# Longer ramp of dense expert blocks before the main loop, partly on native fp32 matmuls over a rebuilt activation tile, with pool lifetimes and staging buffers moved to suit

A Trainium2 kernel in Tile, reviewed for correctness before it was run.

## The reference

~~~python
import math
import jax, jax.numpy as jnp
from jax import lax
import numpy as np
D_MODEL = 1024
BATCH = 1
SEQ = 512
DEPTH = 1
D_MIX = D_MODEL
W_CONF = D_MIX // 4
W_POOL = D_MIX // 4
W_SCONV = D_MIX // 4
W_ATTN = D_MIX - W_CONF - W_POOL - W_SCONV
CONF_WIDTH = 31
POOL_WINDOWS = (2, 4, 8, 16)
POOL_GROUP = W_POOL // len(POOL_WINDOWS)
SCONV_WIDTH = 3
ATTN_HEAD_DIM = 64
ATTN_HEADS = W_ATTN // ATTN_HEAD_DIM
ATTN_BLOCK = 128
SPLIT_SIZES = (W_CONF, W_CONF, W_POOL, W_SCONV, W_SCONV, W_SCONV, W_ATTN, W_ATTN, W_ATTN)
D_IN = sum(SPLIT_SIZES)
PEER_HEADS = 8
PEER_NKEYS = 128
PEER_EXPERTS = PEER_NKEYS * PEER_NKEYS
PEER_DKEY = 256
PEER_TOPK = 16
PEER_CHUNK = 128
DEEPNORM_ALPHA = (2 * DEPTH) ** 0.25
DEEPNORM_BETA = (8 * DEPTH) ** -0.25
LN_EPS = 1e-5
kernel_name = "hybrid_headgroup_peer_deepnorm"
def layer_norm(x, g, b):
    xf = x.astype(jnp.float32)
    mu = jnp.mean(xf, axis=-1, keepdims=True)
    xc = xf - mu
    var = jnp.mean(xc * xc, axis=-1, keepdims=True)
    return (xc * lax.rsqrt(var + LN_EPS) * g + b).astype(x.dtype)
def depthwise_causal_conv(x, w):
    k_width, ch = w.shape
    return lax.conv_general_dilated(
        x, w[:, None, :].astype(x.dtype), window_strides=(1,), padding=[(k_width - 1, 0)],
        dimension_numbers=("NWC", "WIO", "NWC"), feature_group_count=ch)
def conformer_conv(a_val, a_gate, conv_w, conv_b, norm_g, norm_b):
    u = a_val * jax.nn.sigmoid(a_gate)
    h = depthwise_causal_conv(u, conv_w) + conv_b
    return jax.nn.silu(layer_norm(h, norm_g, norm_b))
def multiscale_pool(p, pool_w, pool_scale):
    bn, s, _ = p.shape
    groups = p.reshape(bn, s, len(POOL_WINDOWS), POOL_GROUP)
    t = jnp.arange(s)
    outs = []
    for g, win in enumerate(POOL_WINDOWS):
        xg = groups[:, :, g, :].astype(jnp.float32)
        cs = jnp.cumsum(xg, axis=1)
        prev = jnp.pad(cs, ((0, 0), (win, 0), (0, 0)))[:, :s]
        count = jnp.minimum(t + 1, win).astype(jnp.float32)
        outs.append((cs - prev) / count[None, :, None] - xg)
    pooled = jnp.stack(outs, axis=2).astype(p.dtype)
    mixed = jnp.einsum("bsgc,gce->bsge", pooled, pool_w)
    return mixed.reshape(bn, s, W_POOL) * pool_scale
def stick_breaking_attention(q, k, v):
    bn, s, _ = q.shape
    nb = s // ATTN_BLOCK
    def heads(a):
        return a.reshape(bn, s, ATTN_HEADS, ATTN_HEAD_DIM).transpose(0, 2, 1, 3)
    q, k, v = heads(q), heads(k), heads(v)
    q_blocks = q.reshape(bn, ATTN_HEADS, nb, ATTN_BLOCK, ATTN_HEAD_DIM).transpose(2, 0, 1, 3, 4)
    k_pos = jnp.arange(s)
    scale = ATTN_HEAD_DIM ** -0.5
    def block(args):
        q_blk, blk = args
        z = jnp.einsum("bhqd,bhkd->bhqk", q_blk, k).astype(jnp.float32) * scale
        q_pos = blk * ATTN_BLOCK + jnp.arange(ATTN_BLOCK)
        causal = k_pos[None, :] < q_pos[:, None]
        log_stay = jnp.where(causal, jax.nn.log_sigmoid(-z), 0.0)
        cum = jnp.cumsum(log_stay, axis=-1)
        log_w = jax.nn.log_sigmoid(z) + (cum[..., -1:] - cum)
        w = jnp.where(causal, jnp.exp(log_w), 0.0)
        return jnp.einsum("bhqk,bhkd->bhqd", w.astype(v.dtype), v)
    out = lax.map(block, (q_blocks, jnp.arange(nb)))
    return out.transpose(1, 0, 3, 2, 4).reshape(bn, s, W_ATTN)
def token_mix(x, w_in, conv_a_w, conv_a_b, norm_a_g, norm_a_b, pool_w, pool_scale, conv_c_w, w_out):
    proj = jnp.einsum("bsd,de->bse", x, w_in)
    split_points = [int(i) for i in np.cumsum(SPLIT_SIZES)[:-1]]
    a_val, a_gate, p_in, c_h, c_gate_b, c_gate_c, q, k, v = jnp.split(proj, split_points, axis=-1)
    y_a = conformer_conv(a_val, a_gate, conv_a_w, conv_a_b, norm_a_g, norm_a_b)
    y_b = multiscale_pool(p_in, pool_w, pool_scale)
    y_c = c_gate_b * depthwise_causal_conv(c_gate_c * c_h, conv_c_w)
    y_d = stick_breaking_attention(q, k, v)
    y = jnp.concatenate([y_a, y_b, y_c, y_d], axis=-1)
    return jnp.einsum("bse,ed->bsd", y, w_out)
def peer_ffn(x, wq, sub_keys, u_tab, v_tab):
    bn, s, d = x.shape
    t = bn * s
    xf = x.reshape(t, d)
    q = (xf @ wq).reshape(t, PEER_HEADS, 2, PEER_DKEY // 2)
    scores = jnp.einsum("thpc,hpnc->thpn", q, sub_keys).astype(jnp.float32)
    s_top, i_top = lax.top_k(scores, PEER_TOPK)
    cand_s = (s_top[:, :, 0, :, None] + s_top[:, :, 1, None, :]).reshape(t, PEER_HEADS, PEER_TOPK * PEER_TOPK)
    cand_i = (i_top[:, :, 0, :, None] * PEER_NKEYS + i_top[:, :, 1, None, :]).reshape(t, PEER_HEADS, PEER_TOPK * PEER_TOPK)
    best_s, best_pos = lax.top_k(cand_s, PEER_TOPK)
    expert_idx = jnp.take_along_axis(cand_i, best_pos, axis=-1)
    gates = jax.nn.softmax(best_s, axis=-1)
    n_chunks = t // PEER_CHUNK
    def chunk(args):
        xc, ec, gc = args
        u = jnp.take(u_tab, ec, axis=0)
        act = jax.nn.gelu(jnp.einsum("cd,chkd->chk", xc, u).astype(jnp.float32)) * gc
        vv = jnp.take(v_tab, ec, axis=0)
        return jnp.einsum("chk,chkd->cd", act.astype(vv.dtype), vv)
    out = lax.map(chunk, (xf.reshape(n_chunks, PEER_CHUNK, d),
                          expert_idx.reshape(n_chunks, PEER_CHUNK, PEER_HEADS, PEER_TOPK),
                          gates.reshape(n_chunks, PEER_CHUNK, PEER_HEADS, PEER_TOPK)))
    return out.reshape(bn, s, d).astype(x.dtype)
def setup_inputs(seed: int = 0) -> dict:
    key = jax.random.key(seed)
    ks = jax.random.split(key, 20)
    L = DEPTH
    def nrm(k, shape, scale):
        return jax.random.normal(k, shape, jnp.float32) * scale
    return {
        "x": nrm(ks[0], (BATCH, SEQ, D_MODEL), 1.0),
        "w_in": nrm(ks[1], (L, D_MODEL, D_IN), D_MODEL ** -0.5),
        "conv_a_w": nrm(ks[2], (L, CONF_WIDTH, W_CONF), CONF_WIDTH ** -0.5),
        "conv_a_b": nrm(ks[3], (L, W_CONF), 0.02),
        "norm_a_g": 1.0 + nrm(ks[4], (L, W_CONF), 0.02),
        "norm_a_b": nrm(ks[5], (L, W_CONF), 0.02),
        "pool_w": nrm(ks[6], (L, len(POOL_WINDOWS), POOL_GROUP, POOL_GROUP), POOL_GROUP ** -0.5),
        "pool_scale": 1.0 + nrm(ks[7], (L, W_POOL), 0.02),
        "conv_c_w": nrm(ks[8], (L, SCONV_WIDTH, W_SCONV), SCONV_WIDTH ** -0.5),
        "w_out": nrm(ks[9], (L, D_MIX, D_MODEL), D_MIX ** -0.5 * DEEPNORM_BETA),
        "ln1_g": 1.0 + nrm(ks[10], (L, D_MODEL), 0.02),
        "ln1_b": nrm(ks[11], (L, D_MODEL), 0.02),
        "peer_wq": nrm(ks[12], (L, D_MODEL, PEER_HEADS * PEER_DKEY), D_MODEL ** -0.5),
        "peer_keys": nrm(ks[13], (L, PEER_HEADS, 2, PEER_NKEYS, PEER_DKEY // 2), (PEER_DKEY // 2) ** -0.5),
        "peer_u": nrm(ks[14], (L, PEER_EXPERTS, D_MODEL), D_MODEL ** -0.5),
        "peer_v": nrm(ks[15], (L, PEER_EXPERTS, D_MODEL), PEER_HEADS ** -0.5 * DEEPNORM_BETA),
        "ln2_g": 1.0 + nrm(ks[16], (L, D_MODEL), 0.02),
        "ln2_b": nrm(ks[17], (L, D_MODEL), 0.02),
    }
def reference(x, w_in, conv_a_w, conv_a_b, norm_a_g, norm_a_b, pool_w, pool_scale, conv_c_w, w_out,
              ln1_g, ln1_b, peer_wq, peer_keys, peer_u, peer_v, ln2_g, ln2_b):
    for l in range(DEPTH):
        m = token_mix(x, w_in[l], conv_a_w[l], conv_a_b[l], norm_a_g[l], norm_a_b[l],
                      pool_w[l], pool_scale[l], conv_c_w[l], w_out[l])
        x = layer_norm(DEEPNORM_ALPHA * x + m, ln1_g[l], ln1_b[l])
        f = peer_ffn(x, peer_wq[l], peer_keys[l], peer_u[l], peer_v[l])
        x = layer_norm(DEEPNORM_ALPHA * x + f, ln2_g[l], ln2_b[l])
    return x
_first_inputs = setup_inputs
def setup_inputs(seed=0):
    import zlib
    import numpy as np
    out = dict(_first_inputs(seed))
    spreads = {}
    factors = {'conv_a_b': 6.54,
     'norm_a_g': 8.0,
     'norm_a_b': 8.0,
     'pool_scale': 7.699,
     'ln2_g': 2.855,
     'ln2_b': 2.874}
    for name, (base, spread) in spreads.items():
        noise = np.random.default_rng([zlib.crc32(name.encode()), seed]).standard_normal(out[name].shape)
        drawn = base * np.exp(spread * noise) if base else spread * noise
        out[name] = __import__('jax').numpy.asarray(drawn.astype(out[name].dtype))
    for name, factor in factors.items():
        out[name] = (out[name] * factor).astype(out[name].dtype)
    return out
_narrow_inputs = setup_inputs
def setup_inputs(seed=0):
    out = dict(_narrow_inputs(seed))
    wider = {'norm_a_g': 4.25, 'norm_a_b': 3.93, 'pool_scale': 3.59, 'ln2_g': 3.21, 'ln2_b': 3.21}
    for name, times in wider.items():
        mean = out[name].mean()
        out[name] = (mean + times * (out[name] - mean)).astype(out[name].dtype)
    return out
_drawn_inputs = setup_inputs
def setup_inputs(seed=0):
    import zlib
    import numpy as np
    out = dict(_drawn_inputs(seed))
    spreads = {}
    factors = {}
    for name, (base, spread) in spreads.items():
        noise = np.random.default_rng([zlib.crc32(name.encode()), seed]).standard_normal(out[name].shape)
        drawn = base * np.exp(spread * noise) if base else spread * noise
        out[name] = __import__('jax').numpy.asarray(drawn.astype(out[name].dtype))
    for name, factor in factors.items():
        out[name] = (out[name] * factor).astype(out[name].dtype)
    return out
~~~

## The kernel before

This version passed the check below.

Parts that the change does not touch are left out, as marked.

~~~python
from collections import deque
from contextlib import ExitStack
import numpy as np
import concourse.bass as bass
import concourse.tile as tile
from concourse import mybir
from concourse._compat import with_exitstack
F32 = mybir.dt.float32
FR = mybir.dt.float32r
F16 = mybir.dt.float16
BF = mybir.dt.bfloat16
I32 = mybir.dt.int32
U32 = mybir.dt.uint32
AF = mybir.ActivationFunctionType
OP = mybir.AluOpType
AX = mybir.AxisListType
PSUM = bass.MemoryType.PSUM
ALPHA = 2.0 ** 0.25
EPS = 1e-5
NEG = -1e30
T = 512
D = 1024
NI = 128
NB = T // 128
NH = 8
TOPK = 16
WINDOWS = (2, 4, 8, 16)
ROWLEN = [TOPK // (a + 1) for a in range(TOPK)]
START = np.concatenate([[0], np.cumsum(ROWLEN)[:-1]]).astype(np.float32)
NCAND = int(sum(ROWLEN))
ROWGROUPS = []
for _a in range(TOPK):
    if ROWGROUPS and ROWGROUPS[-1][2] == ROWLEN[_a]:
        ROWGROUPS[-1][1] += 1
    else:
        ROWGROUPS.append([_a, 1, ROWLEN[_a]])
SPT = 256
NU = SPT // 128
ND = T - SPT
GSCALE = 4096.0
SG = 32
TG = 512 // SG
NG = ND // TG
NQ = NI // SG
RB = 56
RAMP = 16
RSLOT = 16
GDOTS = 0
RFILL = 3
TFILL = (20, 12, 4, 2, 4)
NWARM = 11
GA = 3
NGAT = 9
EH = 16
NRAW = 3
GWIN = ((14, 31), (38, 62), (70, 94))
QUOTA = ((14, 5), (31, 3.5))
GLAST = 3
NATV = 31
BUNCH = 8
def constants():
    p = np.arange(128)
    ident = np.eye(128, dtype=np.float32)
    ntri = -(p[:, None] >= p[None, :]).astype(np.float32)
    mneg = (p[:, None] >= p[None, :]).astype(np.float32) * np.float32(NEG)
# ... lines 66 to 84 left out
CST, WHERE = constants()
NCS = WHERE["start"][0]
@with_exitstack
def hybrid_kernel(ctx, tc, cst, xT, x, w_in, conv_a, vec_a, pool_w, conv_c, w_out, ln,
# ... lines 89 to 92 left out
    const = ctx.enter_context(tc.tile_pool(name="const", bufs=1))
    wts = ctx.enter_context(tc.tile_pool(name="wts", bufs=1))
    xtp = ctx.enter_context(tc.tile_pool(name="xtp", bufs=1))
    psw = ctx.enter_context(tc.tile_pool(name="psw", bufs=2, space=PSUM))
    dram = ctx.enter_context(tc.tile_pool(name="dram", bufs=1, space=bass.MemoryType.DRAM))
    def copy_act(o, i, scale=1.0):
        return act.activation(o, i, AF.Copy, scale=scale)
    def sub(o, a, b, eng=dve):
        eng.tensor_tensor(out=o, in0=a, in1=b, op=OP.subtract)
    def split(raw, hi, lo, eng=dve):
        copy_act(hi, raw)
        sub(lo, raw, hi.bitcast(F32), eng)
    def load_raw(src):
        raw = wts.tile([128, 8, 128], F32, name="wraw", bufs=NRAW)
        sp.dma_start(raw, src)
        return raw
    def split_w(raw, eng=dve, where=wts, bufs=2):
        hi = where.tile([128, 8, 128], FR, name="whi", bufs=bufs)
        lo = where.tile([128, 8, 128], FR, name="wlo", bufs=bufs)
        split(raw, hi, lo, eng)
        return hi, lo
    def three_pass(ps, lhs, rhs, start, stop):
        (lh, ll), (rh, rl) = lhs, rhs
        pe.matmul(ps, lh, rh, start=start, stop=False)
        pe.matmul(ps, lh, rl, start=False, stop=False)
        pe.matmul(ps, ll, rh, start=False, stop=stop)
    def mm8(ps, w, xs, cols, ks=range(8)):
        for k in ks:
            three_pass(ps, (w[0][:, k, :], w[1][:, k, :]), (xs[0][:, k, cols], xs[1][:, k, cols]), k == 0, k == 7)
    ident = const.tile([128, 128], F32, name="ident")
    iota = const.tile([128, 128, 4], F16, name="iota")
    eps = const.tile([128, 1], F32, name="eps")
    one = const.tile([128, 1], F32, name="one")
    startc = const.tile([128, TOPK, TOPK], F16, name="startc")
    rankc = const.tile([128, TOPK, TOPK], F16, name="rankc")
    dstart = const.tile([128, TOPK], F32, name="dstart")
    i1T = const.tile([128, ND], F16, name="i1T")
    i2T = const.tile([128, ND], F16, name="i2T")
    gTh = const.tile([128, ND], F16, name="gTh")
    gTl = const.tile([128, ND], F16, name="gTl")
    x1Td = tuple(xtp.tile([128, 8, ND], FR, name=n) for n in ("x1Tdh", "x1Tdl"))
    x1s = [xtp.tile([128, D], F32, name=f"x1s{i}") for i in range(NU)]
    x1d = dram.tile([128, NB, D], F32, name="x1d")
    qctx = ctx.enter_context(ExitStack())
    qsp = qctx.enter_context(tc.tile_pool(name="qsp", bufs=2, side="right"))
    x1Ts = tuple(qsp.tile([128, 8, SPT], FR, name=n, bufs=1) for n in ("x1Tsh", "x1Tsl"))
    x1T = (x1Ts, x1Td)
    with ExitStack() as fctx:
        mx = fctx.enter_context(tc.tile_pool(name="mx", bufs=1))
        mixps = fctx.enter_context(ExitStack())
        fps = mixps.enter_context(tc.tile_pool(name="mps", bufs=1, space=PSUM))
        xh = mx.tile([128, 8, T], FR, name="bigh")
        xl = mx.tile([128, 8, T], FR, name="bigl")
        order = [2, 0, 12, 14, 16, 17, 3, 1, 13, 15, 4, 5, 10, 6, 11, 7, 8, 9]
        raws, splits = {}, {}
        def fetch(i):
            if i < len(order):
                raws[i] = load_raw(w_in[order[i]])
        def ready(i, eng=pool):
            if i in raws:
                splits[i] = split_w(raws.pop(i), eng)
        def ready_halves(i, eng):
            raw = raws.pop(i)
            splits[i] = [wts.tile([128, 8, 128], FR, name=n, bufs=2) for n in ("whi", "wlo")]
            for k in (slice(0, 4), slice(4, 8)):
                split(raw[:, k], *(t[:, k] for t in splits[i]), eng)
        xr = mx.tile([128, 8, T], F32, name="wo")
# ... lines 160 to 163 left out
        zero = mx.tile([128, T], BF, name="sp", bufs=1)
        dve.memset(zero, 0.0)
        wps = psw.tile([128, T], F32, name="w")
# ... lines 167 to 179 left out
        cva = mx.tile([128, 2, 31], F32, name="cva")
        sp.dma_start(cva, conv_a)
        va = mx.tile([128, 4, 2], F32, name="va")
        sp.dma_start(va, vec_a)
        cs = mx.tile([128, NCS], F32, name="cs")
        sp.dma_start(cs, cst[:, :NCS])
        cs2 = mx.tile([128, CST.shape[1] - NCS], F32, name="ab", bufs=1)
        sp.dma_start(cs2, cst[:, NCS:])
        cvc = mx.tile([128, 2, 3], F32, name="cvc")
        sp.dma_start(cvc, conv_c)
        pw = mx.tile([128, 2, 128], F32, name="pw")
        pool.memset(pw, 0.0)
        for g in range(4):
            h = 64 * (g % 2)
            sp.dma_start(pw[h:h + 64, g // 2, h:h + 64], pool_w[g])
        def cut(name):
            o, n = WHERE[name]
            return cs[:, o:o + n] if o < NCS else cs2[:, o - NCS:o - NCS + n]
        dve.memset(eps, EPS)
        dve.memset(one, 1.0)
        dve.tensor_copy(ident, cut("ident"))
        identb = mx.tile([128, 128], BF, name="identb")
        dve.tensor_copy(identb, cut("ident"))
        mneg = mx.tile([128, 128], BF, name="mneg")
        dve.tensor_copy(mneg, cut("mneg"))
        dve.tensor_copy(iota.rearrange("p a b -> p (a b)"), cut("iota"))
        dve.tensor_copy(startc.rearrange("p a b -> p (a b)"), cut("start"))
        dve.tensor_copy(rankc.rearrange("p a b -> p (a b)"), cut("rank"))
        dve.tensor_copy(dstart, cut("dstart"))
        ntri, nones, meanm = cut("ntri"), cut("nones"), cut("mean")
        tri = [mx.tile([128, 128], FR, name=n) for n in ("trir", "onesr")]
        for t, a in zip(tri, (ntri, nones)):
            dve.tensor_copy(t, a)
        icnt = cut("icnt").rearrange("p (c t) -> p c t", c=2)
        fills = deque()
        def soon(n, h):
            fills.insert(n, lambda: attn_p(h))
        def fill(n):
            for _ in range(n):
                if fills:
                    fills.popleft()()
        step = [0]
        begun = {}
        def begin(i):
            last = i == len(order) - 1
            ps = psw.tile([128, T], F32, name="w") if last else fps.tile([128, T], F32, name="b", bufs=3)
            mm8(ps, splits.pop(i), (xh, xl), slice(0, T))
# ... lines 227 to 238 left out
        qT = mx.tile([128, 2, T], F32, name="qT")
        kvh = mx.tile([128, 4 * 2 * T + 64], F32, name="kvh")
# ... lines 241 to 245 left out
        def put_v(n, c):
            vT = mx.tile([128, T], F32, name="sg", bufs=2)
            project(n, lambda ps: copy_act(vT, ps))
            return vT
        def turn_v(c, vT):
            ps = psw.tile([128, NB, 128], F32, name="w")
# ... lines 252 to 254 left out
        OFF = [0, 512, 1024, 896]
        NK = [512, 384, 256, 128]
        att = {}
        def attn_z(h):
            c, hp = divmod(h, 2)
            rows = slice(64 * hp, 64 * hp + 64)
            z = fps.tile([128, 3 * 512], F32, name="z", bufs=1)
# ... lines 262 to 267 left out
            ab = mx.tile([128, 1280], F32, name="ab", bufs=1)
# ... lines 269 to 272 left out
        def attn_p(h):
            z, ab = att[h]
            s = mx.tile([128, 1280], F32, name="sp", bufs=1)
            dve.scalar_tensor_tensor(s, z[:, :1280], 0.0, ab, op0=OP.max, op1=OP.add)
            hi = mx.tile([128, 1280 - 128], FR, name="sh", bufs=1)
            lo = mx.tile([128, 1280 - 128], FR, name="ab", bufs=1)
# ... lines 279 to 284 left out
        def attn_s(h):
# ... lines 286 to 296 left out
            w = mx.tile([128, 1280], F32, name="ab", bufs=1)
            act.activation(w, z[:, :1280], AF.Exp)
            att[h] = w
        def attn_o(h):
# ... lines 301 to 303 left out
            if hp == 0:
                att["av"] = psw.tile([128, T], F32, name="w")
# ... lines 306 to 313 left out
        ua = mx.tile([128, 2, 30 + T], F32, name="ua")
        dve.memset(ua[:, :, :30], 0.0)
        hA = mx.tile([128, 2, T], F32, name="hA")
        def gate(n, c):
            sg = mx.tile([128, T], F32, name="sg", bufs=2)
# ... lines 319 to 336 left out
        ut = mx.tile([128, 2, 2 + T], F32, name="ut")
# ... lines 338 to 340 left out
        def short_value(n, c, g):
            project(n, times(ut[:, c, 2:], g))
            h = mx.tile([128, T], F32, name="h3", bufs=2)
# ... lines 344 to 350 left out
        L = 16 + T
        up, dn = slice(64, 128), slice(0, 64)
        pooled = mx.tile([128, 2, T], F32, name="pooled")
        def pool_in(n, c):
            p = mx.tile([128, L], F32, name="pp", bufs=2)
            pool.memset(p[:, :16], 0.0)
            project(n, lambda ps: copy_act(p[:, 16:], ps))
            sums = [kvh[:, 6 * T + L * i:6 * T + L * i + L] for i in range(2)]
            def dbl(dst, src, d, r):
                fills.append(lambda: dve.tensor_copy(dst[r, :d], src[r, :d]))
                fills.append(lambda: dve.tensor_tensor(out=dst[r, d:], in0=src[r, d:], in1=src[r, :L - d], op=OP.add))
            def finish(r, s, w):
                t16 = mx.tile([128, 16], F32, name="t16", bufs=2)
# ... lines 364 to 378 left out
        def pool_mix(c):
            pm = fps.tile([128, T], F32, name="b", bufs=3)
            pe.matmul(pm, pw[:, c, :], pooled[:, c, :], start=True, stop=True)
            act.activation(pooled[:, c, :], pm, AF.Copy, scale=va[:, 3, c:c + 1])
        wo = [mx.tile([128, 8, 512], F32, name=n) for n in ("wo", "wo1")]
# ... lines 384 to 423 left out
        pm = fps.tile([128, T], F32, name="b", bufs=3)
        for c in range(2):
            pe.matmul(pm, meanm, hA[:, c, :], start=c == 0, stop=c == 1)
        sq = [mx.tile([128, T], F32, name="sg", bufs=2) for c in range(2)]
# ... lines 428 to 435 left out
        def wo_split(k, eng=dve):
            raw = wo[0][:, k:k + 2, :]
            tiles = [wts.tile([128, 8, 128], FR, name=n, bufs=2).rearrange("p a c -> p (a c)").rearrange(
# ... lines 439 to 444 left out
        ylo = mx.tile([128, 2, T], FR, name="sh", bufs=1)
        for c in range(2):
            y_split(6 + c, qT[:, c, :], mx.tile([128, T], FR, name="pp", bufs=2), ylo[:, c, :], pool)
        wo_split(6, pool)
        pool_mix(0)
        pool_mix(1)
        pv = fps.tile([128, T], F32, name="b", bufs=3)
        for c in range(2):
            pe.matmul(pv, meanm, sq[c], start=c == 0, stop=c == 1)
        rs = mx.tile([128, T], F32, name="h3", bufs=2)
        act.activation(rs, pv, AF.Sqrt, bias=eps)
        dve.reciprocal(rs, rs)
        short_out(0, 1)
        yh = mx.tile([128, 8, T], FR, name="bigh")
        ylo = mx.tile([128, 2, T], FR, name="ua")
# ... lines 460 to 462 left out
        for c in range(2):
            dve.tensor_tensor(out=hA[:, c, :], in0=hA[:, c, :], in1=rs, op=OP.mult)
            act.activation(hA[:, c, :], hA[:, c, :], AF.Silu, bias=va[:, 2, c:c + 1], scale=va[:, 1, c:c + 1])
        mixps.close()
        fps = qctx.enter_context(tc.tile_pool(name="fps", bufs=1, space=PSUM))
        xb = mx.tile([128, 4, D], F32, name="bigl")
        lnr = [mx.tile([128, D], F32, name=n, bufs=1) for n in ("ab", "sp")]
        for b in range(NB):
            sp.dma_start(xb[:, b, :], x[128 * b:128 * b + 128, :])
        for i in range(2):
            sp.dma_start(lnr[i], ln[i:i + 1, :].to_broadcast([128, D]))
        hps = [0, 1]
        hraw = {h: load_raw(wq[h]) for h in (0, 1, 2)}
        hw = {}
        korder = (6, 7, 2, 3, 4, 5, 0, 1)
        first = [fps.tile([128, 512], F32, name="b", bufs=6) for _ in range(NB)]
# ... lines 479 to 482 left out
        st = [mx.tile([128, 2, 6], F32, name="st", bufs=4) for _ in range(NB)]
        def add_half(b, hf, ps):
            cc = slice(512 * hf, 512 * hf + 512)
            r = xb[:, b, cc]
            dve.scalar_tensor_tensor(r, r, ALPHA, ps, op0=OP.mult, op1=OP.add)
            dve.bn_stats(st[b][:, hf, :], r)
        mix_first(6)
# ... lines 490 to 495 left out
        for c in range(2):
            y_split(c, hA[:, c, :], yh[:, 4 + c, :], mx.tile([128, T], FR, name="sg", bufs=2))
# ... lines 498 to 500 left out
        wh = mx.tile([128, 8, 512], FR, name="kvh")
        wl = mx.tile([128, 8, 512], FR, name="wo")
# ... lines 503 to 509 left out
        def mix_second(b):
            s = slice(128 * b, 128 * b + 128)
            ps = fps.tile([128, 512], F32, name="b", bufs=6)
# ... lines 513 to 515 left out
            mvs[b] = mx.tile([128, 2], F32, name="mv", bufs=2)
            dve.bn_aggr(mvs[b], st[b].rearrange("p a b -> p (a b)"))
        def mix_norm(b):
            r, mv = xb[:, b, :], mvs.pop(b)
            sd = mx.tile([128, 1], F32, name="sd", bufs=2)
# ... lines 521 to 526 left out
        def turn_x(b):
            x1 = x1t.pop(b)
            for q in range(2):
                ps = fps.tile([128, 4, 128], F32, name="b", bufs=6)
# ... lines 531 to 540 left out
        def q_half(h, hf):
            if hf == 0:
                hq[h] = fps.tile([128, T], F32, name="b", bufs=6)
# ... lines 544 to 554 left out
    mp = ctx.enter_context(tc.tile_pool(name="mp", bufs=1))
    ring = mp.tile([128, RB, ND], F32, name="ring")
    idxs = [mp.tile([128, 128], I32, name=f"idx{i}") for i in range(NU)]
    gss = [mp.tile([128, 128], F32, name=f"gs{i}") for i in range(NU)]
    idxT = mp.tile([128, SPT], I32, name="idxT")
    expand = mp.tile([128, 4, EH, 32], F32, name="expand")
    usplit, uraw, gl = {}, {}, {}
    ucount = [0, 0]
    def u_load(b):
        while ucount[0] <= min(b, NI - 1):
            uraw[ucount[0]] = load_raw(uT[ucount[0]])
            ucount[0] += 1
    def u_split(b, eng=dve, *where):
        while ucount[1] <= min(b, NI - 1):
            usplit[ucount[1]] = split_w(uraw.pop(ucount[1]), eng, *where)
            ucount[1] += 1
    def h_part(b, ps, ks):
        mm8(ps, usplit[b], x1Td, slice(0, ND), ks)
        if ks[-1] == 7:
            usplit.pop(b)
            if b < RSLOT:
                gl[b] = ring[:, SG + b, :]
            elif b < RAMP:
                gl[b] = expand.rearrange("p a b c -> p (a b c)").rearrange("p (s n) -> p s n", n=ND)[:, b - RSLOT, :]
            else:
                gl[b] = mp.tile([128, ND], F32, name="gl", bufs=2)
            act.activation(gl[b], ps, AF.Gelu_apprx_tanh)
    def h_psum():
        return psw.tile([128, 512], F32, name="w")[:, :ND]
    def h_block(b):
        h_part(b, h_psum(), range(8))
    ramp = [0, None, 0]
    ramp_eng = [pool]
    extra = set()
    def ramp_split(*where):
        if ucount[1] < RAMP:
            u_load(ucount[1])
            u_split(ucount[1], ramp_eng[0], *where)
            u_load(ucount[1])
    def ramp_owed(n):
        while n and ramp[2]:
            ramp_split()
            ramp[2] -= 1
            n -= 1
    def ramp_fill(n, keep=False):
        for _ in range(n):
            b, k = divmod(ramp[0], 8)
            if b == ucount[1]:
                return
            if k == 0:
                ramp[1] = h_psum()
            h_part(b, ramp[1], [k])
            ramp[0] += 1
            if k == 7 and b not in extra:
                ramp[2] += 1
                if not keep:
                    ramp_owed(9)
    with ExitStack() as rctx:
        rt = rctx.enter_context(tc.tile_pool(name="rt", bufs=1, side="right"))
        keys = {}
        def keys_load(hp):
            if hp < 16:
                keys[hp] = rt.tile([128, 128], F32, name="keys", bufs=3)
                sp.dma_start(keys[hp], keysT[:, hp, :])
        for hp in range(3):
            keys_load(hp)
        bsA = rt.tile([128, NB, NH, TOPK], F32, name="bsA")
        i1A = rt.tile([128, NB, NH, TOPK], F32, name="i1A")
        i2A = rt.tile([128, NB, NH, TOPK], F32, name="i2A")
        pkz = [rt.tile([128, NB, TOPK + 1], F32, name=f"pkz{i}") for i in range(2)]
        i2z = [rt.tile([128, NB, TOPK + 1], F32, name=f"i2z{i}") for i in range(2)]
        for t in pkz + i2z:
            pool.memset(t[:, :, 0:1], 0.0)
        tops = {}
        def scores(hp, q):
            ps = fps.tile([128, NB, 128], F32, name="b", bufs=6)
            for b in range(NB):
                pe.matmul(ps[:, b, :], q[:, 128 * b:128 * b + 128], keys[hp], start=True, stop=True)
            keys_load(hp + 3)
            sc = rt.tile([128, NB, 128], F32, name="sc", bufs=3)
            copy_act(sc, ps)
            return sc
        def top16(val, idx, src):
            for r8 in range(2):
                s8 = slice(8 * r8, 8 * r8 + 8)
# ... lines 640 to 646 left out
        def route_a(hp, sc):
            h, half = divmod(hp, 2)
            if half == 0:
                tops[h] = (rt.tile([128, 2, NB, TOPK], F32, name="s_top", bufs=2),
                           rt.tile([128, 2, NB, TOPK], U32, name="i_top", bufs=2))
# ... lines 652 to 657 left out
        def route_b(h):
            s_top, i_top = tops.pop(h)
            dl = rt.tile([128, 2, NB, TOPK], F32, name="dl", bufs=2)
            cand = rt.tile([128, NB, NCAND], F32, name="cand", bufs=2)
# ... lines 662 to 671 left out
        def lookup(val, table, delta, dt=F32):
            ge = rt.tile([128, NB, TOPK, TOPK], F16, name="ge", bufs=2)
            dve.tensor_tensor(out=ge, in0=val[:, :, None, :].to_broadcast([128, NB, TOPK, TOPK]),
                              in1=table[:, None].to_broadcast([128, NB, TOPK, TOPK]), op=OP.is_ge)
            pr = rt.tile([128, NB, TOPK, TOPK], dt, name="pr", bufs=2)
# ... lines 677 to 687 left out
        def route_c(h, dl, cand):
            pos = rt.tile([128, NB, TOPK], U32, name="pos", bufs=2)
            top16(bsA[:, :, h, :], pos, cand)
            pf = rt.tile([128, NB, TOPK], F16, name="pf", bufs=2)
            dve.tensor_copy(pf, pos)
            return dl, pf, lookup(pf, startc, dl[:, 0])
        def route_d(h, dl, pf, pr):
            pki = rt.tile([128, NB, TOPK], I32, name="pki", bufs=2)
            add_up(pki, pr)
            sti = rt.tile([128, NB, TOPK], I32, name="sti", bufs=2)
            dve.tensor_scalar(sti, pki, 63, None, op0=OP.bitwise_and)
            i1i = rt.tile([128, NB, TOPK], I32, name="i1i", bufs=2)
            dve.tensor_scalar(i1i, pki, 6, None, op0=OP.logical_shift_right)
            bf = rt.tile([128, NB, TOPK], F16, name="bf", bufs=2)
            sub(bf, pf, sti)
            pool.tensor_copy(i1A[:, :, h, :], i1i)
            return lookup(bf, rankc, dl[:, 1], F16)
        def route_e(h, pr):
            add_half(i2A[:, :, h, :], pr)
        def wq_load(hp):
            if hp < 16:
                hraw[hp] = load_raw(wq[hp])
        def wq_split(hp):
            if hp < 16:
                hw[hp] = split_w(hraw.pop(hp), pool, rt, 3)
        def q_proj(hp):
            ps = fps.tile([128, T], F32, name="b", bufs=6)
            w = hw.pop(hp)
            for hf in range(2):
                mm8(ps[:, 256 * hf:256 * hf + 256], w, x1T[hf], slice(0, 256))
            q = rt.tile([128, T], F32, name="qs", bufs=2)
            copy_act(q, ps)
            return q
        def ramp_more(hp):
            if hp >= 14:
                extra.add(ucount[1])
                ramp_split(rt, 3)
            if hp < 16:
                ramp_fill(RFILL)
        sc, state, qs = {}, {}, {}
        for h in hps:
            q_half(h, 1)
            qs[h] = rt.tile([128, T], F32, name="qs", bufs=2)
            copy_act(qs[h], hq[h])
            if h == 0:
                wq_split(2)
        wq_load(3)
        wq_load(4)
        for hp in hps:
            sc[hp] = scores(hp, qs.pop(hp))
        wq_split(3)
        ramp_split()
        route_a(0, sc.pop(0))
        for hp in range(2, 17):
            wq_split(hp + 2)
# ... lines 743 to 745 left out
            if hp == 2:
                ramp_split()
            if hp > 2:
                ramp_more(hp)
            route_a(hp - 1, sc.pop(hp - 1))
            if hp < 16:
                sc[hp] = scores(hp, q)
            if hp % 2 == 0:
                h = hp // 2
                state[h - 1] = route_b(h - 1)
                if h > 1:
                    state[h - 2] = route_d(h - 2, *state[h - 2])
            else:
                h = hp // 2
                if h > 1:
                    route_e(h - 2, state.pop(h - 2))
                state[h - 1] = route_c(h - 1, *state[h - 1])
        ramp_fill(TFILL[0], True)
        ramp_owed(1)
        gm = rt.tile([128, NB, 128], F32, name="sc", bufs=3)
        gh = gm.rearrange("p t (h k) -> p (t h) k", h=NH)
        bsv = bsA.rearrange("p t h k -> p (t h) k")
        every = [128, NB * NH, TOPK]
        sm = rt.tile([128, NB * NH], F32, name="sm")
        i1v = i1A.rearrange("p t h k -> p t (h k)")
        i2v = i2A.rearrange("p t h k -> p t (h k)")
        def turn(src):
            ps = fps.tile([128, T], F32, name="b", bufs=6)
            for b in range(SPT // 128, NB):
                pe.transpose(ps[:, 128 * b:128 * b + 128], src[:, b, :], ident)
            return ps[:, SPT:]
        state[7] = route_c(7, *state[7])
        ramp_fill(TFILL[1], True)
        ramp_owed(2)
        route_e(6, state.pop(6))
        sub(gh, bsv, bsv[:, :, 0:1].to_broadcast(every))
        state[7] = route_d(7, *state[7])
        ramp_owed(1)
        act.activation(gh, gh, AF.Exp)
        ramp_fill(TFILL[2], True)
        dve.tensor_reduce(out=sm, in_=gh, axis=AX.X, op=OP.add)
        dve.reciprocal(sm, sm)
        dve.tensor_tensor(out=gh, in0=gh, in1=sm[:, :, None].to_broadcast(every), op=OP.mult)
        ramp_owed(1)
        copy_act(i1T, turn(i1v))
        route_e(7, state.pop(7))
        ef = rt.tile([128, NU, 128], F32, name="ef")
        dve.scalar_tensor_tensor(ef, i1v[:, :NU, :], 128.0, i2v[:, :NU, :], op0=OP.mult, op1=OP.add)
        for i in range(NU):
            dve.tensor_copy(idxs[i], ef[:, i, :])
        gps = turn(gm)
        gf = rt.tile([128, NB, 128], F32, name="sc", bufs=3).rearrange("p t n -> p (t n)")[:, :ND]
        copy_act(gf, gps, scale=GSCALE)
        copy_act(gTh, gf)
        copy_act(i2T, turn(i2v))
        eps_ = fps.tile([128, T], F32, name="b", bufs=6)
        for i in range(NU):
            pe.transpose(eps_[:, 128 * i:128 * i + 128], ef[:, i, :], ident)
            copy_act(gss[i], gm[:, i, :])
        sub(gTl, gf, gTh)
        ramp_fill(TFILL[3], True)
        dve.tensor_copy(idxT, eps_[:, :SPT])
        ramp_owed(9)
        ramp_fill(TFILL[4])
    qctx.close()
    def g_hot(q, tg, where, bufs):
        s = slice(tg * TG, tg * TG + TG)
        n4 = TG // 4
        def four(t):
            return t[:, s].rearrange("p (g f) -> p g f", f=4)[:, :, None, :]
        B = where.tile([128, n4, 128, 4], F16, name="ohB", bufs=bufs)
        A = where.tile([128, n4, SG, 4], F16, name="ohA", bufs=bufs)
        Ag = where.tile([128, n4, 2 * SG, 4], F16, name="ohAg", bufs=bufs)
        every = [128, n4, SG, 4]
        def hot_a():
            dve.tensor_tensor(out=A, in0=four(i1T).to_broadcast(every),
                              in1=iota[:, None, SG * q:SG * q + SG, :].to_broadcast(every), op=OP.is_equal)
        def hot_h():
            dve.tensor_tensor(out=Ag[:, :, :SG, :], in0=A, in1=four(gTh).to_broadcast(every), op=OP.mult)
        def hot_l():
            dve.tensor_tensor(out=Ag[:, :, SG:, :], in0=A, in1=four(gTl).to_broadcast(every), op=OP.mult)
        def hot_b():
            dve.tensor_tensor(out=B, in0=four(i2T).to_broadcast([128, n4, 128, 4]),
                              in1=iota[:, None].to_broadcast([128, n4, 128, 4]), op=OP.is_equal)
        return (hot_b, hot_a, hot_h, hot_l), (q, tg, B, Ag)
    def ring_parts(q):
        i = 0
        while i < SG:
            slot = (SG * q + i) % RB
            n = min(SG - i, RB - slot)
            yield i, slot, n
            i += n
    def g_token(q, tg, B, Ag, ps, t):
        g, f = divmod(t, 4)
        pe.matmul(ps[:, t, :], B[:, g, :, f], Ag[:, g, :SG, f], start=True, stop=False)
        pe.matmul(ps[:, t, :], B[:, g, :, f], Ag[:, g, SG:, f], start=False, stop=True)
    def g_out(q, tg, ps):
        for i, slot, n in ring_parts(q):
            copy_act(ring[:, slot:slot + n, tg * TG:tg * TG + TG].rearrange("p s t -> p t s"), ps[:, :, i:i + n])
    vraw, vsp, A2, af = {}, {}, {}, {}
    vcount = [0]
    def v_load(top):
        while vcount[0] <= min(top, NI - 1):
            b = vcount[0]
            vcount[0] += 1
            src = v[128 * b:128 * b + 128, :].rearrange("p (a c) -> p a c", a=8)
            if b < 2:
                vraw[b] = load_raw(src)
            else:
                vraw[b] = mp2.tile([128, 8, 128], F32, name="vraw", bufs=2)
                sp.dma_start(vraw[b], src)
    def v_split(b, eng=dve):
        if b < NATV:
            return
        if b < NI:
            if b < NI - 1:
                vh, vl = [mp2.tile([128, D], FR, name=n, bufs=2) for n in ("vh", "vl")]
            else:
                vh, vl = [wts.tile([128, 8, 128], FR, name=n, bufs=2).rearrange("p a c -> p (a c)") for n in ("whi", "wlo")]
            split(vraw.pop(b).rearrange("p a c -> p (a c)"), vh, vl, eng)
            vsp[b] = (vh, vl)
    def a_mul(b):
        if b < NI:
            af[b] = mp2.tile([128, ND], F32, name="af", bufs=2)
            dve.scalar_tensor_tensor(af[b], gl.pop(b), 1.0 / GSCALE, ring[:, b % RB, :], op0=OP.mult, op1=OP.mult)
    def a_high(b):
        if NATV <= b < NI:
            A2[b] = mp2.tile([128, 2 * ND], FR, name="A2", bufs=2)
            copy_act(A2[b][:, :ND], af[b])
    def a_low(b):
        if NATV <= b < NI:
            sub(A2[b][:, ND:], af.pop(b), A2[b][:, :ND].bitcast(F32))
    gp = ctx.enter_context(tc.tile_pool(name="gp", bufs=1))
    dots = gp.tile([128, 128], F32, name="dots")
    gats, gq, sparse = {}, deque(), deque()
    held = [0]
    def spare():
        return gp.tile([128, D], F32, name="gat", bufs=NGAT)
    def pull():
        while gq and held[0] < NGAT:
            kind, i, j = gq.popleft()
            t = spare()
            gats[kind, i, j] = t
            held[0] += 1
            if kind == "l":
                sp.dma_start(t, ln[2 + i:3 + i, :].to_broadcast([128, D]))
            if kind == "x":
                sp.dma_start(t, x1d[:, NU + i, :])
            if kind not in "uv":
                continue
            table, idx = (u, idxs[i][:, j:j + 1]) if kind == "u" else (v, idxT[:, 128 * i + j:128 * i + j + 1])
            pool.indirect_dma_start(out=t, out_offset=None, in_=table,
                                    in_offset=bass.IndirectOffsetOnAxis(ap=idx, axis=0))
    def sparse_u(i, j):
        t = gats.pop(("u", i, j))
        dve.scalar_tensor_tensor(t, t, 1.0, x1s[i], op0=OP.mult, op1=OP.mult, accum_out=dots[:, j:j + 1])
        held[0] -= 1
    def add_u(i, j):
        gq.append(("u", i, j))
        sparse.append((1, lambda: sparse_u(i, j)))
    for j in range(128):
        add_u(0, j)
    pull()
    ramp_eng[0] = dve
    with tc.tile_pool(name="gps", bufs=4, space=PSUM) as gps, tc.tile_pool(name="gsb", bufs=1) as gsb:
        ahead = deque()
        NGH = 8 * RAMP - ramp[0] - 6
        for tg in range(NG + GA):
            if tg < NG:
                make, mm = g_hot(0, tg, gsb, GA + 1)
                for f in make:
                    f()
                ahead.append(mm)
                for _ in range(GDOTS if tg else 0):
                    sparse.popleft()[1]()
                    pull()
            if tg == NG - 3:
                v_load(1)
            if tg >= GA:
                mm = ahead.popleft()
                ps = gps.tile([128, TG, SG], F32, name="g")
                for t in range(TG):
                    g_token(*mm, ps, t)
                g_out(*mm[:2], ps)
                ramp_fill((tg - GA + 1) * NGH // NG - (tg - GA) * NGH // NG)
    mp2 = ctx.enter_context(tc.tile_pool(name="mp2", bufs=1))
    coef = mp2.tile([128, 128], F32, name="coef")
    coefT = mp2.tile([128, 4, 32], F32, name="coefT")
    pacc = ctx.enter_context(tc.tile_pool(name="pacc", bufs=1, space=PSUM))
    tiles = [(t0, [pacc.tile([128, 512], F32, name=f"acc{t0}_{hf}") for hf in range(2)]) for t0 in range(SPT, T, 128)]
    facc = [pacc.tile([128, 512], F32, name=f"facc{hf}") for hf in range(2)]
    hbank, gbank = [psw.tile([128, 512], F32, name="w") for _ in range(2)]
    def sparse_act(i):
        act.activation(coef, dots, AF.Gelu_apprx_tanh)
        dve.tensor_tensor(out=coef, in0=coef, in1=gss[i], op=OP.mult)
    def sparse_turn():
        ps = hbank[:, 256:384]
        pe.transpose(ps, coef, ident)
        copy_act(coefT.rearrange("p a b -> p (a b)"), ps)
    def sparse_expand(k):
        pool.memset(expand, 0.0)
        flat = expand.rearrange("p a b c -> p a (b c)")
        copy_act(flat[:, :, EH * k:EH * k + 33 * (EH - 1) + 1:33], coefT[:, :, EH * k:EH * k + EH])
    def sparse_v(i, r):
        ts = [gats.pop(("v", i, 32 * j + r)) for j in range(4)]
        for hf in range(2):
            for j in range(4):
                pe.matmul(facc[hf][32 * j:32 * j + 32, :], expand[:, j, r % EH, :], ts[j][:, 512 * hf:512 * hf + 512],
                          start=r == 0, stop=r == 31)
        held[0] -= 4
    fin = {}
    def finish_a(key, f, x1):
        fs = mp2.tile([128, 4], F32, name="fs", bufs=4)
# ... lines 959 to 1001 left out
    def add_turn():
        sparse.append((0, sparse_turn))
        sparse.append((0, lambda: sparse_expand(0)))
    add_act(0)
    for k in range(32):
# ... lines 1007 to 1011 left out
    add_act(1)
    gq.append(("s", 0, 0))
    gq.extend(("l", i, 0) for i in range(2))
    sparse.append((0, lambda: finish_a(0, facc, x1s[0])))
    add_turn()
    sparse.append((1, lambda: finish_q(0)))
    sparse.append((0, finish_0))
    sparse.append((1, finish_1))
    for k in range(32):
        add_v(1, k)
    gq.extend(("l", i, 1) for i in range(2))
    gq.extend(("x", i, 0) for i in range(2))
    sparse.append((1, lambda: finish_a(128, facc, x1s[1])))
    sparse.append((1, lambda: finish_q(128)))
    quota = []
    early = GDOTS * (NG - 1)
    for end, n in QUOTA:
        i = end - len(quota)
        quota += [int(n * (k + 1)) - int(n * k) for k in range(i)]
    done, last = sum(quota), NI - GLAST - len(quota)
    for i in range(last):
        quota.append((512 - early - done) * (i + 1) // last - (512 - early - done) * i // last)
    quota += [4] * (NI - len(quota))
    debt = [0, 0, 0]
    def work(b, share):
        if b >= len(quota):
            return
        if debt[2] != b:
            debt[1], debt[2] = 0, b
        n = int(quota[b] * share + 1e-6)
        debt[0] += n - debt[1]
        debt[1] = n
        while sparse and debt[0] > 0:
            used, f = sparse.popleft()
            f()
            debt[0] -= used
            pull()
    pull()
    v_split(0)
    a_mul(0)
    a_high(0)
    a_low(0)
    ramp_fill(100)
    plan = {}
    for q, (lo, hi) in enumerate(GWIN, 1):
        for tg in range(NG):
            plan.setdefault(lo + (hi - lo) * tg // NG, []).append((q, tg))
    ready_g, filled = {}, []
    def hot_all(b):
        for q, tg in plan.get(b, ()):
            make, mm = g_hot(q, tg, mp2, 2)
            for f in make:
                f()
            ready_g[b] = mm
    def v_tile(b, i, slots):
        t0, acc = tiles[i]
        c = t0 - SPT
        if b < NATV:
            raw = vraw[b].rearrange("p a c -> p (a c)")
            for hf in range(2):
                pe.matmul(acc[hf], af[b][:, c:c + 128], raw[:, 512 * hf:512 * hf + 512], start=b == 0, stop=False)
                for _ in range(3):
                    slots()
# ... lines 1075 to 1083 left out
    def h_run(b, slots):
# ... lines 1085 to 1090 left out
        gl[b] = mp2.tile([128, ND], F32, name="gl", bufs=2)
        act.activation(gl[b], ps, AF.Gelu_apprx_tanh)
    hot_all(0)
    for b in range(NI - 2):
        run_h = RAMP <= b + 1 < NI - 1
        mm = ready_g.pop(b, None)
        total = 36 if run_h else 12
        wait = 6 if run_h else 2
        seen = [0, 0]
        gps = gbank.rearrange("p (t s) -> p t s", s=SG)
# ... lines 1101 to 1175 left out
def kernel(**inputs):
# ... lines 1177 to 1180 left out
    args = [nc.dram_tensor(f"in_{n}", a.shape, mybir.dt.from_np(a.dtype), kind="ExternalInput").ap()
            for n, a in arrays.items()]
    args.append(nc.dram_tensor("out_0", (T, D), F32, kind="ExternalOutput").ap())
# ... lines 1184 to 1188 left out
~~~

## The change

The change raises the number of dense `u` blocks finished before the main loop from 16 to 24, to fill PE time during routing and the first one-hot phase. Only the first `RSPL = 6` blocks use the three-pass float32r split. Later blocks multiply the raw fp32 weights against a full fp32 copy of the dense activations, which `native_x` rebuilds from the high and low parts through an identity matmul into the retired `x1Tsh` slot. To make room, the PSUM pool gets its own exit stack, `qsp` lives until the one-hot phase ends, `GA` drops to 2, and the first `v` blocks stage in `gp` instead of `wraw`.

~~~diff
--- before.py
+++ after.py
@@ -42,15 +42,15 @@
 TG = 512 // SG
 NG = ND // TG
 NQ = NI // SG
 RB = 56
-RAMP = 16
+RAMP = 24
+RSPL = 6
 RSLOT = 16
-GDOTS = 0
 RFILL = 3
-TFILL = (20, 12, 4, 2, 4)
+TFILL = (80, 8, 8, 8)
 NWARM = 11
-GA = 3
+GA = 2
 NGAT = 9
 EH = 16
 NRAW = 3
 GWIN = ((14, 31), (38, 62), (70, 94))
@@ -119,8 +119,9 @@
     def mm8(ps, w, xs, cols, ks=range(8)):
         for k in ks:
             three_pass(ps, (w[0][:, k, :], w[1][:, k, :]), (xs[0][:, k, cols], xs[1][:, k, cols]), k == 0, k == 7)
     ident = const.tile([128, 128], F32, name="ident")
+    identr = const.tile([128, 128], FR, name="identr")
     iota = const.tile([128, 128, 4], F16, name="iota")
     eps = const.tile([128, 1], F32, name="eps")
     one = const.tile([128, 1], F32, name="one")
     startc = const.tile([128, TOPK, TOPK], F16, name="startc")
@@ -133,8 +134,9 @@
     x1Td = tuple(xtp.tile([128, 8, ND], FR, name=n) for n in ("x1Tdh", "x1Tdl"))
     x1s = [xtp.tile([128, D], F32, name=f"x1s{i}") for i in range(NU)]
     x1d = dram.tile([128, NB, D], F32, name="x1d")
     qctx = ctx.enter_context(ExitStack())
+    pctx = ctx.enter_context(ExitStack())
     qsp = qctx.enter_context(tc.tile_pool(name="qsp", bufs=2, side="right"))
     x1Ts = tuple(qsp.tile([128, 8, SPT], FR, name=n, bufs=1) for n in ("x1Tsh", "x1Tsl"))
     x1T = (x1Ts, x1Td)
     with ExitStack() as fctx:
@@ -197,8 +199,9 @@
             return cs[:, o:o + n] if o < NCS else cs2[:, o - NCS:o - NCS + n]
         dve.memset(eps, EPS)
         dve.memset(one, 1.0)
         dve.tensor_copy(ident, cut("ident"))
+        dve.tensor_copy(identr, cut("ident"))
         identb = mx.tile([128, 128], BF, name="identb")
         dve.tensor_copy(identb, cut("ident"))
         mneg = mx.tile([128, 128], BF, name="mneg")
         dve.tensor_copy(mneg, cut("mneg"))
@@ -463,9 +466,9 @@
         for c in range(2):
             dve.tensor_tensor(out=hA[:, c, :], in0=hA[:, c, :], in1=rs, op=OP.mult)
             act.activation(hA[:, c, :], hA[:, c, :], AF.Silu, bias=va[:, 2, c:c + 1], scale=va[:, 1, c:c + 1])
         mixps.close()
-        fps = qctx.enter_context(tc.tile_pool(name="fps", bufs=1, space=PSUM))
+        fps = pctx.enter_context(tc.tile_pool(name="fps", bufs=1, space=PSUM))
         xb = mx.tile([128, 4, D], F32, name="bigl")
         lnr = [mx.tile([128, D], F32, name=n, bufs=1) for n in ("ab", "sp")]
         for b in range(NB):
             sp.dma_start(xb[:, b, :], x[128 * b:128 * b + 128, :])
@@ -567,49 +570,60 @@
     def u_split(b, eng=dve, *where):
         while ucount[1] <= min(b, NI - 1):
             usplit[ucount[1]] = split_w(uraw.pop(ucount[1]), eng, *where)
             ucount[1] += 1
+    def h_gelu(b, ps):
+        if b < RSLOT:
+            gl[b] = ring[:, SG + b, :]
+        elif b < RAMP:
+            gl[b] = expand.rearrange("p a b c -> p (a b c)").rearrange("p (s n) -> p s n", n=ND)[:, b - RSLOT, :]
+        else:
+            gl[b] = mp.tile([128, ND], F32, name="gl", bufs=2)
+        act.activation(gl[b], ps, AF.Gelu_apprx_tanh)
     def h_part(b, ps, ks):
         mm8(ps, usplit[b], x1Td, slice(0, ND), ks)
         if ks[-1] == 7:
             usplit.pop(b)
-            if b < RSLOT:
-                gl[b] = ring[:, SG + b, :]
-            elif b < RAMP:
-                gl[b] = expand.rearrange("p a b c -> p (a b c)").rearrange("p (s n) -> p s n", n=ND)[:, b - RSLOT, :]
-            else:
-                gl[b] = mp.tile([128, ND], F32, name="gl", bufs=2)
-            act.activation(gl[b], ps, AF.Gelu_apprx_tanh)
+            h_gelu(b, ps)
     def h_psum():
         return psw.tile([128, 512], F32, name="w")[:, :ND]
     def h_block(b):
         h_part(b, h_psum(), range(8))
     ramp = [0, None, 0]
-    ramp_eng = [pool]
-    extra = set()
-    def ramp_split(*where):
-        if ucount[1] < RAMP:
+    native = {}
+    def ramp_split():
+        if ucount[1] < RSPL:
             u_load(ucount[1])
-            u_split(ucount[1], ramp_eng[0], *where)
+            u_split(ucount[1], pool)
             u_load(ucount[1])
-    def ramp_owed(n):
-        while n and ramp[2]:
-            ramp_split()
-            ramp[2] -= 1
-            n -= 1
-    def ramp_fill(n, keep=False):
+    def ramp_fill(n):
         for _ in range(n):
             b, k = divmod(ramp[0], 8)
-            if b == ucount[1]:
+            if b == (ucount[1] if b < RSPL else RAMP):
                 return
             if k == 0:
                 ramp[1] = h_psum()
-            h_part(b, ramp[1], [k])
+            if b < RSPL:
+                h_part(b, ramp[1], [k])
+                if k == 7:
+                    ramp_split()
+            else:
+                u_load(b + 2)
+                pe.matmul(ramp[1], uraw[b][:, k, :], native["x"][:, k, :], start=k == 0, stop=k == 7)
+                if k == 7:
+                    uraw.pop(b)
+                    ucount[1] = b + 1
+                    h_gelu(b, ramp[1])
             ramp[0] += 1
-            if k == 7 and b not in extra:
-                ramp[2] += 1
-                if not keep:
-                    ramp_owed(9)
+    def native_x():
+        x = qsp.tile([128, 8, SPT], FR, name="x1Tsh", bufs=1).bitcast(F32)
+        for k in range(0, 8, 2):
+            ps = fps.tile([128, 2, ND], F32, name="b", bufs=6)
+            for i in range(2):
+                for p in range(2):
+                    pe.matmul(ps[:, i, :], identr, x1Td[p][:, k + i, :], start=p == 0, stop=p == 1)
+            copy_act(x[:, k:k + 2, :], ps)
+        native["x"] = x
     with ExitStack() as rctx:
         rt = rctx.enter_context(tc.tile_pool(name="rt", bufs=1, side="right"))
         keys = {}
         def keys_load(hp):
@@ -718,11 +732,8 @@
             q = rt.tile([128, T], F32, name="qs", bufs=2)
             copy_act(q, ps)
             return q
         def ramp_more(hp):
-            if hp >= 14:
-                extra.add(ucount[1])
-                ramp_split(rt, 3)
             if hp < 16:
                 ramp_fill(RFILL)
         sc, state, qs = {}, {}, {}
         for h in hps:
@@ -759,10 +770,10 @@
                 h = hp // 2
                 if h > 1:
                     route_e(h - 2, state.pop(h - 2))
                 state[h - 1] = route_c(h - 1, *state[h - 1])
-        ramp_fill(TFILL[0], True)
-        ramp_owed(1)
+        native_x()
+        ramp_fill(TFILL[0])
         gm = rt.tile([128, NB, 128], F32, name="sc", bufs=3)
         gh = gm.rearrange("p t (h k) -> p (t h) k", h=NH)
         bsv = bsA.rearrange("p t h k -> p (t h) k")
         every = [128, NB * NH, TOPK]
@@ -774,27 +785,24 @@
             for b in range(SPT // 128, NB):
                 pe.transpose(ps[:, 128 * b:128 * b + 128], src[:, b, :], ident)
             return ps[:, SPT:]
         state[7] = route_c(7, *state[7])
-        ramp_fill(TFILL[1], True)
-        ramp_owed(2)
         route_e(6, state.pop(6))
         sub(gh, bsv, bsv[:, :, 0:1].to_broadcast(every))
         state[7] = route_d(7, *state[7])
-        ramp_owed(1)
         act.activation(gh, gh, AF.Exp)
-        ramp_fill(TFILL[2], True)
         dve.tensor_reduce(out=sm, in_=gh, axis=AX.X, op=OP.add)
         dve.reciprocal(sm, sm)
         dve.tensor_tensor(out=gh, in0=gh, in1=sm[:, :, None].to_broadcast(every), op=OP.mult)
-        ramp_owed(1)
         copy_act(i1T, turn(i1v))
+        ramp_fill(TFILL[1])
         route_e(7, state.pop(7))
         ef = rt.tile([128, NU, 128], F32, name="ef")
         dve.scalar_tensor_tensor(ef, i1v[:, :NU, :], 128.0, i2v[:, :NU, :], op0=OP.mult, op1=OP.add)
         for i in range(NU):
             dve.tensor_copy(idxs[i], ef[:, i, :])
         gps = turn(gm)
+        ramp_fill(TFILL[2])
         gf = rt.tile([128, NB, 128], F32, name="sc", bufs=3).rearrange("p t n -> p (t n)")[:, :ND]
         copy_act(gf, gps, scale=GSCALE)
         copy_act(gTh, gf)
         copy_act(i2T, turn(i2v))
@@ -802,13 +810,11 @@
         for i in range(NU):
             pe.transpose(eps_[:, 128 * i:128 * i + 128], ef[:, i, :], ident)
             copy_act(gss[i], gm[:, i, :])
         sub(gTl, gf, gTh)
-        ramp_fill(TFILL[3], True)
+        ramp_fill(TFILL[3])
         dve.tensor_copy(idxT, eps_[:, :SPT])
-        ramp_owed(9)
-        ramp_fill(TFILL[4])
-    qctx.close()
+    pctx.close()
     def g_hot(q, tg, where, bufs):
         s = slice(tg * TG, tg * TG + TG)
         n4 = TG // 4
         def four(t):
@@ -847,14 +853,10 @@
     def v_load(top):
         while vcount[0] <= min(top, NI - 1):
             b = vcount[0]
             vcount[0] += 1
-            src = v[128 * b:128 * b + 128, :].rearrange("p (a c) -> p a c", a=8)
-            if b < 2:
-                vraw[b] = load_raw(src)
-            else:
-                vraw[b] = mp2.tile([128, 8, 128], F32, name="vraw", bufs=2)
-                sp.dma_start(vraw[b], src)
+            vraw[b] = gp.tile([128, 8, 128], F32, name="vraw", bufs=2)
+            sp.dma_start(vraw[b], v[128 * b:128 * b + 128, :].rearrange("p (a c) -> p a c", a=8))
     def v_split(b, eng=dve):
         if b < NATV:
             return
         if b < NI:
@@ -905,21 +907,17 @@
         sparse.append((1, lambda: sparse_u(i, j)))
     for j in range(128):
         add_u(0, j)
     pull()
-    ramp_eng[0] = dve
     with tc.tile_pool(name="gps", bufs=4, space=PSUM) as gps, tc.tile_pool(name="gsb", bufs=1) as gsb:
         ahead = deque()
-        NGH = 8 * RAMP - ramp[0] - 6
+        NGH = 8 * RAMP - ramp[0]
         for tg in range(NG + GA):
             if tg < NG:
                 make, mm = g_hot(0, tg, gsb, GA + 1)
                 for f in make:
                     f()
                 ahead.append(mm)
-                for _ in range(GDOTS if tg else 0):
-                    sparse.popleft()[1]()
-                    pull()
             if tg == NG - 3:
                 v_load(1)
             if tg >= GA:
                 mm = ahead.popleft()
@@ -927,8 +925,9 @@
                 for t in range(TG):
                     g_token(*mm, ps, t)
                 g_out(*mm[:2], ps)
                 ramp_fill((tg - GA + 1) * NGH // NG - (tg - GA) * NGH // NG)
+    qctx.close()
     mp2 = ctx.enter_context(tc.tile_pool(name="mp2", bufs=1))
     coef = mp2.tile([128, 128], F32, name="coef")
     coefT = mp2.tile([128, 4, 32], F32, name="coefT")
     pacc = ctx.enter_context(tc.tile_pool(name="pacc", bufs=1, space=PSUM))
@@ -1023,15 +1022,14 @@
     gq.extend(("x", i, 0) for i in range(2))
     sparse.append((1, lambda: finish_a(128, facc, x1s[1])))
     sparse.append((1, lambda: finish_q(128)))
     quota = []
-    early = GDOTS * (NG - 1)
     for end, n in QUOTA:
         i = end - len(quota)
         quota += [int(n * (k + 1)) - int(n * k) for k in range(i)]
     done, last = sum(quota), NI - GLAST - len(quota)
     for i in range(last):
-        quota.append((512 - early - done) * (i + 1) // last - (512 - early - done) * i // last)
+        quota.append((512 - done) * (i + 1) // last - (512 - done) * i // last)
     quota += [4] * (NI - len(quota))
     debt = [0, 0, 0]
     def work(b, share):
         if b >= len(quota):
@@ -1050,9 +1048,8 @@
     v_split(0)
     a_mul(0)
     a_high(0)
     a_low(0)
-    ramp_fill(100)
     plan = {}
     for q, (lo, hi) in enumerate(GWIN, 1):
         for tg in range(NG):
             plan.setdefault(lo + (hi - lo) * tg // NG, []).append((q, tg))
~~~

## The check

The check is the build for the chip, then a run in the instruction-level simulator with its race detector on. The run must end, and the outputs must be finite and agree with the reference within bounds. The ways it can end:

A. it passes
B. a data race: two accesses to the same memory (SBUF, PSUM or DRAM) that nothing orders, a PSUM bank conflict among them
C. a semaphore race: a wait that different increments can meet, or an increment or clear that is not ordered with a wait and can change what the wait sees
D. deadlock or hang: instructions wait on each other for ever, whether the build finds the cycle, the simulator stops, or the run times out
E. NaN or inf turns up in an output or on the way
F. wrong values: finite, but they differ from the reference by more than the check allows
G. a read of memory that was never written or still holds another tile's data, or an access out of bounds
H. the build refuses the kernel: no space, an operand or instruction that the hardware rules do not allow, or a check of the builder such as low-precision accumulation
I. the chip stops the program with an error

## The review, before the run

**Fill counts.** `ramp_fill(RFILL)` runs for hp 3 to 15, giving 39 parts, so blocks 0–3 and seven parts of block 4 precede `native_x()`. `native["x"]` is therefore set before block 6. Splits 0 and 1 come from the two explicit `ramp_split()` calls, and 2–5 follow the ends of blocks 0–3. `usplit[4]` and `usplit[5]` therefore exist. The tail fills (80, 8, 8, 8) reach 143. `NGH = 8 * RAMP - ramp[0]` is 49, and the differences over 16 trips sum to 49, ending at 192. Dropping `ramp_fill(100)` leaves nothing undone.

**`wraw`, three slots.** The last split loads block 6, and block 6 then calls `u_load(8)`. Each later `u_load(b + 2)` needs only the slot of block b-1, whose matmuls are already emitted. The wq loads and splits appear finished by hp 13. At the end blocks 24 and 25 are loaded and `ucount` is [26, 24], which suits the `while`-guarded loaders. The first `h_run` is block 24.

**Native tile.** `x1Tsh` has one buffer, and the old tile is last read by `q_proj(15)`, before `native_x`. The new tile's first write waits for that release. Each `ps` is [128, 2, 256] fp32, exactly one bank. The second half's `start` clears only bits, after the first half is complete, as `q_proj` already does. `identr` is written as FR like `tri`. The native product pairs F32 with F32 in the same k layout as `mm8`. High plus low keeps nearly full precision, so numerics should not worsen.

**Gelu outputs.** Blocks 0–15 use ring slots 32–47, while q=0 `g_out` writes 0–31. Blocks 16–23 use `expand`: 4·16·32 = 2048 floats, which is eight 256-wide slices, exactly enough. `sparse_expand` clears `expand` only after 132 `sparse_u` units. The quota gives 70 by trip 13, about 101 by trip 22 and 128 only at trip 30. `a_mul(23)` should run near trip 22, so the order is right and Tile tracks the overlap.

**One-hot buffers.** `g_hot(0, tg, gsb, GA + 1)` gives three sets. At most three are live, and the fourth reuses the one just consumed.

**`vraw`.** Two slots hold blocks 0 and 1. Later loads wait for the last reader of the block two earlier (`v_tile`, or the split from block 31 on), as the steady state already did, and no cycle appears.

**Main-loop trips 15–22.** They now run without `h_run` but with one-hot tokens. Trip 14 already took this 12-slot path in the passing version.

**PSUM.** `fps` (6) plus `psw` (2) fill eight banks. `pctx.close()` precedes `gps` (4), and `pacc` opens after that. No ramp bank is pending when `hbank` and `gbank` are taken.

**SBUF, bytes per partition, against about 212,992 (the Trainium skill's SBUF page: 224 KiB less 16 KiB of scratch).**
- One-hot phase: const 5,248, wts 28,672, xtp 24,576, mp 68,608, gp 45,568, gsb 21,504, qsp 16,384. The total is 210,560, which fits; `GA = 3` would not.
- Routing phase: about 207,800 from the visible tiles.
- Main loop: 172,672 below `mp2`, plus about 40,064 of visible `mp2` tiles, gives 212,736. `identr` took 512 of the former margin, leaving about 256 for small tiles in the omitted finish code. The scratch tile `("s", 0, 0)` and the four-column `fs` suggest little else is allocated there.
- Mixing phase: a couple of KiB spare if the omitted tags only reuse named slots.

**Pool closing.** `qsp` is alone on the right side once `rt` closes, so closing it after `gsb` and before `mp2` keeps each side's stack order.

The place that deserves the least trust is SBUF space in the main loop, where 512 permanent bytes of `identr` land on an almost full map. Ordering and data flow all close.

Chances: A 74%, B 2%, C 1%, D 4%, E 1%, F 4%, G 2%, H 11%, I 1%.

Forecast: A

## The result

The version passed the check. It also gave the right result on a Trainium2 chip.

## Which parts matter

Each of these was run through the same check:

- the change without its part at lines 587 to 764 (from `ramp_eng = [pool]`) of the kernel before: passed the check

## Why

**The native tile exists before it is read.** `ramp_fill` reaches `native["x"]` only from block 6, which is part 48. `ramp_fill(RFILL)` runs for `hp` 3 to 15, so it makes 13 × 3 = 39 parts before `native_x()`. `RFILL = 4` would make 52. Block 6 would then look up `native["x"]` too early and the build would stop on a missing key (not run).

**Its slot changes hands in order.** `native_x` takes `x1Tsh` with `bufs=1` from `qsp`. The old tile's last readers are the query projections, `mm8(ps[:, 256 * hf:256 * hf + 256], w, x1T[hf], slice(0, 256))`. The routing loop precedes `native_x()`, so the first `copy_act(x[:, k:k + 2, :], ps)` waits for their release. The later native matmuls run as late as the one-hot loop. That is why `qctx.close()` moved below that loop, while `pctx.close()` stays at the old place to free six PSUM banks. Leaving `qsp` to close with `fps` would have ended the tile's pool before its last readers (not run).

**The parts add up.** After 39 parts, `TFILL` adds 80 + 8 + 8 + 8, giving 143. `NGH = 8 * RAMP - ramp[0]` is 49, and the integer shares over 16 trips sum to 49, giving 192 = 8 × 24. Keeping the old `- 6` without `ramp_fill(100)` would have stopped at 186, inside block 23, and `gl.pop(b)` for block 23 would have found nothing (not run). Ending on a whole block also means that no half-built sum sits in `psw` when `hbank` and `gbank` take both its banks.

**The loads stay inside three `wraw` slots.** The last split leaves block 6 loaded. `u_load(b + 2)` for block 6 then fills the three slots with blocks 6, 7 and 8. Each later load of the ramp needs the slot of a block whose matmuls precede it in the code. Moving `vraw` to `gp` keeps the first two `v` blocks out of these slots.

**The results are kept long enough.** Blocks 0 to 15 lie in ring slots 32 to 47, and quarter 0 writes slots 0 to 31. Blocks 16 to 23 lie in `expand`, whose 2048 floats hold exactly eight slices of 256. A `RAMP` of 25 would run past it (not run). `pool.memset(expand, 0.0)` waits behind 132 `sparse_u` items. The quota grants 70 units over trips 0 to 13 and reaches 129 at trip 30, while block 23 is due near trip 22.

**Precision.** `native_x` multiplies both parts by `identr` and adds them in fp32 PSUM. The blocks then use fp32 on both sides. The first half's group stops before the second half's `start`, so the shared bank is safe.

**Space.** The one-hot phase counts to 210,560 bytes per partition. A fourth one-hot set costs 7,168 more, so the old `GA = 3` would exceed the usable space of about 208 KiB (not run).

**What the left-out run decides.** With the old ramp code put back at lines 587 to 764, the check still passes. The native path and the rule for repaying splits are therefore not what makes the result right. `RAMP = 24`, the new fills, the moved pools and the staging change hold with the old ramp code too.

The evidence does not settle how many bytes remain in the main loop, nor the exact trip at which `a_mul(23)` is emitted, since those lines are left out. It says nothing about speed.

## On a chip

A simulator pass leaves open how the chip rounds the float32r identity products and the native fp32 products, and nothing shown states that rounding. The reported run on a Trainium2 chip gave the right result, which closes the question for that run only.

## The review in hindsight

The forecast of A was right. It rested mainly on counting: 39 parts before `native_x()`, 143 after the tail fills, 49 in the one-hot loop, 192 in all. The release order of `x1Tsh` and the exact eight slices of `expand` came with it.

Two steps were weaker than they read. "Routing phase: about 207,800 from the visible tiles" gives a total without its terms, and the main-loop margin of "about 256" bytes leans on tiles in lines left out. The build accepted the kernel, so both phases fit, but the figures themselves were not confirmed.

The ring check also stopped at quarter 0. Quarter 1 begins at trip 14 and its slots start at 32, where blocks 0 to 15 are kept. The passing version kept the same blocks in the same slots, and the diff leaves `GWIN`, `RSLOT`, `RB` and the 12-slot path of trips 0 to 14 as they were, but the review did not say so.

## What to carry to other kernels

When work is moved ahead of a main loop, add up every fill call and compare the sum with the total, since an old remainder and the call that drained it must go together. When a late reader is added to a tile, move the close of its pool behind that reader and recount space in every phase the pool now spans. Results parked in a borrowed buffer need two counts: how many slices fit, and the trip at which the owner first overwrites them.
